# A change to a kernel

A Trainium2 kernel in Tile. Each change is traced through the code before it is run; then its result is given, and at the end why.

## The inputs

From the reference program:

~~~python
D_MODEL = 1024
BATCH = 1
SEQ = 1024
DEPTH = 1
PLE_DIM = 256
HEAD_DIM = 64
FOX_HEADS = 8
SB_HEADS = 8
FOX_WIDTH = FOX_HEADS * HEAD_DIM
SB_WIDTH = SB_HEADS * HEAD_DIM
D_FF = 2816
Q_BLOCK = 128
EPS = 1e-6
FORGET_BIAS_INIT = 2.0
IN_SIZES = (FOX_WIDTH, FOX_WIDTH, FOX_WIDTH, FOX_HEADS, SB_WIDTH, SB_WIDTH, SB_WIDTH, D_MODEL, D_MODEL)
IN_WIDTH = 3 * FOX_WIDTH + FOX_HEADS + 3 * SB_WIDTH + 2 * D_MODEL
kernel_name = "hybrid_fox_stickbreak_macaron_ple"
_drawn_inputs = setup_inputs
def setup_inputs(seed: int = 0) -> dict:
    key = jax.random.key(seed)
    ks = jax.random.split(key, 24)
    def w(k, shape, fan_in):
        return jax.random.normal(k, shape, jnp.float32) * (fan_in ** -0.5)
    def gain(k, shape):
        return 1.0 + 0.05 * jax.random.normal(k, shape, jnp.float32)
    L = DEPTH
    return {
        "x": jax.random.normal(ks[0], (BATCH, SEQ, D_MODEL), jnp.float32),
        "p": jax.random.normal(ks[1], (DEPTH, BATCH, SEQ, PLE_DIM), jnp.float32),
        "ffn1_norm": gain(ks[2], (L, D_MODEL)),
        "ffn1_w_gate": w(ks[3], (L, D_MODEL, D_FF), D_MODEL),
        "ffn1_w_up": w(ks[4], (L, D_MODEL, D_FF), D_MODEL),
        "ffn1_w_down": w(ks[5], (L, D_FF, D_MODEL), D_FF),
        "mix_norm": gain(ks[6], (L, D_MODEL)),
        "w_in": w(ks[7], (L, D_MODEL, IN_WIDTH), D_MODEL),
        "forget_bias": FORGET_BIAS_INIT + 0.1 * jax.random.normal(ks[8], (L, FOX_HEADS), jnp.float32),
        "q_norm": gain(ks[9], (L, HEAD_DIM)),
        "k_norm": gain(ks[10], (L, HEAD_DIM)),
        "w_branch_fox": w(ks[11], (L, FOX_WIDTH, D_MODEL), FOX_WIDTH),
        "w_branch_sb": w(ks[12], (L, SB_WIDTH, D_MODEL), SB_WIDTH),
        "w_out": w(ks[13], (L, D_MODEL, D_MODEL), D_MODEL),
        "ffn2_norm": gain(ks[14], (L, D_MODEL)),
        "ffn2_w_gate": w(ks[15], (L, D_MODEL, D_FF), D_MODEL),
        "ffn2_w_up": w(ks[16], (L, D_MODEL, D_FF), D_MODEL),
        "ffn2_w_down": w(ks[17], (L, D_FF, D_MODEL), D_FF),
        "ple_norm": gain(ks[18], (L, D_MODEL)),
        "w_ple_gate": w(ks[19], (L, D_MODEL, D_MODEL), D_MODEL),
        "w_ple_proj": w(ks[20], (L, PLE_DIM, D_MODEL), PLE_DIM),
    }
def setup_inputs(seed=0):
    import zlib
    import numpy as np
    out = dict(_drawn_inputs(seed))
    spreads = {}
    factors = {'ffn1_norm': 2.688,
     'forget_bias': 33.536,
     'q_norm': 7.221,
     'k_norm': 7.121,
     'ffn2_norm': 3.37,
     'ple_norm': 56.208}
    for name, (base, spread) in spreads.items():
        noise = np.random.default_rng([zlib.crc32(name.encode()), seed]).standard_normal(out[name].shape)
        drawn = base * np.exp(spread * noise) if base else spread * noise
        out[name] = __import__('jax').numpy.asarray(drawn.astype(out[name].dtype))
    for name, factor in factors.items():
        out[name] = (out[name] * factor).astype(out[name].dtype)
    return out
~~~

## The kernel

This version passes the check below. Parts that the changes do not touch are left out, as marked.

~~~python
from contextlib import ExitStack
from itertools import chain as seq, islice
import types
import concourse.bass as bass
import concourse.tile as tile
from concourse import mybir
from concourse._compat import with_exitstack
from concourse.masks import make_identity
F32 = mybir.dt.float32
F32R = mybir.dt.float32r
BF16 = mybir.dt.bfloat16
AF = mybir.ActivationFunctionType
ALU = mybir.AluOpType
AX = mybir.AxisListType
NOSYNC = mybir.DependencyInfo(mybir.DependencyClass.NoSync, mybir.DependencyReason.DATA)
P = 128
S = 1024
D = 1024
FF = 2816
KD = D // P
NT = S // P
NF = FF // 256
HD = 64
NH = 8
# ... lines 25 to 32 stand in the diff
    ctx: ExitStack,
    tc: tile.TileContext,
    x, p, ffn1_norm, ffn1_w_gate, ffn1_w_up, ffn1_w_down, mix_norm, w_in, forget_bias,
    q_norm, k_norm, w_branch_fox, w_branch_sb, w_out, ffn2_norm, ffn2_w_gate, ffn2_w_up,
    ffn2_w_down, ple_norm, w_ple_gate, w_ple_proj, out,
):
    nc = tc.nc
    cp = ctx.enter_context(tc.tile_pool(name="const", bufs=1))
    st = ctx.enter_context(tc.tile_pool(name="stats", bufs=4))
    sb = ctx.enter_context(tc.tile_pool(name="sb", bufs=2))
    pp = ctx.enter_context(tc.tile_pool(name="pp", bufs=2, space=bass.MemoryType.PSUM))
    dp = ctx.enter_context(tc.tile_pool(name="dram", bufs=1, space=bass.MemoryType.DRAM))
    uid = [0]
    def nm(s):
        uid[0] += 1
        return f"{s}_{uid[0]}"
    def slot(tag, shape, dt=F32):
        pad = -shape[-1] % 16
        t = sb.tile([*shape[:-1], shape[-1] + pad], dt, tag=tag, bufs=BUFS[tag], name=nm(tag))
        return t[:, :, :shape[-1]] if pad else t
    def stat(shape, tag, bufs=4):
        return st.tile(shape, F32, tag=tag, bufs=bufs, name=nm(tag))
    ring = [0, 0, 0]
    def bank(tag):
        return pp.tile([P, 512], F32, tag=tag, bufs=PSUM[tag], name=nm("ps"))
# ... lines 58 to 67 left out
    def order(key, ins):
        prev = last.get(key)
        if prev is not None and not manual[0]:
            tc.add_manual_dep(ins.ins, prev.ins.name, NOSYNC, reason="order")
# ... lines 72 to 74 left out
    def run(steps):
        for _ in steps:
            pass
    def weave(steps, side):
        done = 0
        for _ in steps:
            done += 1
            for call in side.pop(done, ()):
                call()
        assert not side
    def split(hi, lo, src, eng_hi, eng_lo, ordered=False):
        a = nc.scalar.copy(hi, src) if eng_hi is nc.scalar else eng_hi.tensor_copy(hi, src)
        b = eng_lo.tensor_sub(lo, src, f(hi))
        if ordered:
            order("act" if eng_hi is nc.scalar else "dve", a)
            order("dve", b)
    def wload(pieces, nk, n, tags=("WH", "WL"), eng_lo=nc.gpsimd):
        return wsplit(wraw_load(pieces, nk, n), nk, n, tags, eng_lo)
    def wraw_load(pieces, nk, n, tag="RAW"):
# ... lines 94 to 100 left out
    def wsplit(raw, nk, n, tags=("WH", "WL"), eng_lo=nc.gpsimd):
# ... lines 102 to 107 left out
    def wlow(raw, hi, nk, n, tag, eng_lo=nc.gpsimd):
# ... lines 109 to 113 left out
        for part in parts:
            ins = eng_lo.tensor_sub(lo[part], raw[part], f(hi[part]))
            if eng_lo is nc.gpsimd:
                order("wl", ins)
        return lo
    def kp(w):
# ... lines 120 to 136 left out
    def norm_begin(X, gain, first=None):
        if first is None:
            gB = slot("PT", [P, D])
# ... lines 140 to 142 left out
        return {"x": X, "g": gB, "hi": slot("H", [P, KD, 512], F32R), "lo": slot("H", [P, KD, 512], F32R), "h": {}, "r": {}}
    def combo_begin(X, gain, first=None, row=False):
        if first is None:
            gB = slot("PT", [P, D])
            if row:
# ... lines 148 to 150 left out
            return {"x": X, "g": gB, "h": {}, "r": {}, "B": [slot("H", [P, 2, 4, 512], F32R) for _ in range(2)]}
        return {"x": X, "g": first["g"], "h": {}, "r": {}}
    def spread(gB):
        ones = slot("T", [1, P])
        nc.vector.memset(ones[:], 1.0)
        banks = [bank("sc") for _ in range(2)]
# ... lines 157 to 161 left out
    def busy(n):
        if not zero:
            zero.append(slot("T", [P, 512], BF16))
# ... lines 165 to 167 left out
        for _ in range(n):
            pe(nc.tensor.matmul(ps[:], zero[0][:, 0:P], zero[0][:], start=True, stop=True))
    def norm_pre(N, t, tag="PT"):
# ... lines 171 to 183 left out
    def norm_mul(N, t):
        nc.vector.scalar_tensor_tensor(N["h"][t][:], N["x"][:, t, :], N["r"].pop(t)[:], N["g"][:], ALU.mult, ALU.mult)
# ... lines 186 to 190 left out
    def norm_post(N, t, new_bank):
        h = N["h"][t]
        cs = slice(t * P, (t + 1) * P)
        for b in range(2):
            v = turn(h, b, new_bank())
            if "B" in N:
                split(N["B"][b][:, 0, :, cs], N["B"][b][:, 1, :, cs], v, nc.scalar, nc.vector)
# ... lines 198 to 200 left out
    def norm_high(N, t, new_bank):
# ... lines 202 to 204 left out
        for b in range(2):
            nc.scalar.copy(N["B"][b][:, 0, :, cs], N["v"][t][b])
    def norm_low(N, t):
        cs = slice(t * P, (t + 1) * P)
        for b, v in enumerate(N["v"].pop(t)):
            nc.vector.tensor_sub(N["B"][b][:, 1, :, cs], v, f(N["B"][b][:, 0, :, cs]))
    def posts(N, at, new_bank):
        side = {}
        for t, i in enumerate(at):
            side.setdefault(i, []).append(lambda t=t: norm_post(N, t, new_bank))
# ... lines 215 to 217 left out
    def finished(X, dst, half, t):
        row = half * 512 + t * P
        nc.sync.dma_start(dst[row:row + P, :], X[half][:, t, :])
    def products(F, rest=()):
        F.load(2)
        for i in range(2):
            F.plain(1, 0, (i,))
            for q in rest[i:i + 1]:
# ... lines 226 to 253 left out
    def up_begin(N, X, gain, F, i):
        if i == 3:
            N.append(combo_begin(X[0], gain))
            N.append(combo_begin(X[1], None, N[0]))
        elif i == 6:
            F.load(0)
    def up_step(N, X, dst, F, i, t):
        if i == 4:
            finished(X, dst, 0, t)
            norm_stat(N[0], t, ("WL", "WL", "WL", "WH")[t])
        elif i == 5:
            norm_mul(N[0], t)
        elif i == 6:
            finished(X, dst, 1, t)
            if t == 3:
                norm_post(N[0], 2, ps1)
            norm_stat(N[1], t, ("PT", "PT", "WH", "KL")[t])
# ... lines 271 to 291 left out
    HOMES = {"12": "X", 3: ("T",) * 4, 5: "H", 6: "H", 7: "X", 4: "X"}
    UP_TAGS = {"raw": {0: ("RAW", "RAW"), 1: ("WH", "WH"), 2: ("RAW", "RAW"), 3: ("WH", "WH"), 4: ("KH", "KL")}, "sum": {1: "WH", 2: "KL", 3: "KL"}, "w": ("Q", "Q", "KH", "KH"), "hl": ("WL", "WL", "WL", "KL") + ("PT",) * 4 + ("WL", "WL", "WL", "PT"), "B": HOMES}
# ... lines 294 to 303 left out
    def make_down(wdown, hid, chunks, scale, sum_tags):
# ... lines 305 to 311 left out
        def wd_block(c, k, dh, tags):
            out = []
            for (j0, j1), tag in zip(pairs(c), tags):
                t = slot(tag, [P, 2, 512])[:, 0:j1 - j0, :]
                nc.sync.dma_start(t, wdown[k][:, j0:j1, dh * 512:dh * 512 + 512])
                out.append(t)
# ... lines 318 to 332 left out
        def load_hid(c, i, held=None):
            raw = A_[c, i] = []
            tags = (("GF", "RN"), ("KH", "KL"), ("Q", "Q"))[(7 * c + i) % 3]
            for (j0, j1), tag in zip(pairs(c), tags):
                if held is not None and j1 == chunks[c][1]:
# ... lines 338 to 340 left out
                raw.append(t)
            if held is not None:
                raw.append(held)
        def operand(c, i, which, k, src):
            if (c, i) not in OP:
                OP[c, i] = slot("H", [P, 2, 4, 512], F32R), slot("H", [P, 2, 4, 512], F32R)
# ... lines 347 to 350 left out
        def prep(c, i):
            wt = D_[c, *((0, 0), (1, 0), ("t2",), ("t1",), (1, 1), (0, 1), (1, 0))[i]]
            for which, src in ((1, wt), (0, A_.pop((c, i), ()))):
# ... lines 354 to 356 left out
            if c + 1 < len(chunks):
                if i == 3:
                    wd_block(c + 1, 0, 0, ("WH", "WH"))
                    wd_block(c + 1, 1, 0, (("RAW", "RAW"), ("WL", "WL"))[(c + 1) % 2])
                elif i == 5:
                    wd_block(c + 1, 0, 1, ("T", "T"))
                    wd_block(c + 1, 1, 1, ("T", "T"))
            if c and i < 2 or i in (3, 4):
                wd_sums(c, (1, 2, None, 3, 4)[i])
        def product(c, i, X):
# ... lines 367 to 370 left out
            act, wt = OP.pop((c, i))
# ... lines 372 to 379 left out
            def evict(t):
                xs = X[half][:, t, d * 512:d * 512 + 512]
# ... lines 382 to 393 left out
    def make_up(N, src, nm_, tags, first_fn, first_done=None, over=None):
        B = {}
        W, hls, E = {}, {}, {}
        turns = {"hl": 0, "t": 0}
        def cyc(key, tags):
            turns[key] += 1
            return tags[(turns[key] - 1) % len(tags)]
        def load(n):
            W[n] = {"r": [slot(t, [P, 4, 256]) for t in tags["raw"].get(n, (("WH", "WH"), ("KH", "KL"))[n % 2])]}
            for kh in range(2):
                nc.sync.dma_start(W[n]["r"][kh][:], src(n)[:, 4 * kh:4 * kh + 4, :])
        def part(n, m):
            r = W[n]["r"]
            one, two = slice(0, P), slice(P, 256)
            if m in (6, 7):
                return W[n]["s"][:, 7 - m]
            return {1: r[0][:, :, one], 5: r[0][:, :, two], 2: r[1][:, :, one], 3: r[1][:, :, one], 4: r[1][:, :, two]}[m]
        def plain(f_, half, parts=(0, 1), out=True):
# ... lines 412 to 415 left out
            for kh in parts:
                hl, rb = hls[0, ((1, 2), (5, 4))[f_][kh]], B[("12", 3)[kh]] if half else N[0]["B"][kh]
# ... lines 418 to 423 left out
        def silu(f_, half):
            if 0 not in E:
                E[0] = [slot(t, [P, 2, 512]) for t in ("GF", "RN")]
            nc.scalar.activation(E[0][f_][:, half, :], bank_of.pop("plain")[:], first_fn)
            if first_done is not None and half:
                first_done(0, f_, E[0][f_])
        def sums(n, eng=nc.gpsimd):
            W[n]["s"] = slot(tags["sum"].get(n, "RAW"), [P, 2, 4, P])
            a11, a21, a22, s3, s2 = part(n, 1), part(n, 5), part(n, 4), part(n, 7), part(n, 6)
# ... lines 433 to 435 left out
        def last_sum(n, eng=nc.gpsimd):
            eng.tensor_sub(part(n, 2), part(n, 2), part(n, 6))
        def prep(n, m):
            if m == (2 if n == 3 else 1) and n > 2:
                sums(n, nc.vector if n == 3 else nc.gpsimd)
            k = turns["hl"]
            turns["hl"] += 1
            tag = tags["hl"][k] if k < len(tags["hl"]) else ("WL", "WL", "WL", "Q", "Q", "PT")[k % 6]
            hl = hls[n, m] = slot(tag, [P, 2, 4, P], F32R)
            split(hl[:, 0], hl[:, 1], part(n, m), nc.scalar, nc.vector)
            if m == 2 and n > 2:
                last_sum(n)
            if m == 3:
                if n + 2 < nm_:
                    load(n + 2)
                elif over is not None:
                    over(n + 2 - nm_)
        bank_of = {}
        def product(n, m):
# ... lines 455 to 459 left out
            hl = hls.pop((n, m))
# ... lines 461 to 466 left out
        def rhs(m, b, k):
            return right(B[m], b, k)
        def home(m):
            tag = tags["B"][m]
# ... lines 471 to 473 left out
        def pieces(m, a, cs):
            t = B[m]
# ... lines 476 to 478 left out
        def put(m, cs, src, low=True):
            for (ks, hi), (_, lo) in zip(pieces(m, 0, cs), pieces(m, 1, cs)):
# ... lines 481 to 488 left out
        def combo_a(q):
            h = N[1]["h"][q]
            cs = slice(q * P, (q + 1) * P)
            if q == 0:
                B[1], B[2] = N[0]["B"]
                B[3] = home(3)
                B["12"] = home("12")
# ... lines 496 to 501 left out
        def combo_t(q):
            cs = slice(q * P, (q + 1) * P)
            if q == 0:
                B[5] = home(5)
# ... lines 506 to 509 left out
            elif q % 2 == 0:
                C["t1"][q // 2] = slot(("RN", "GF")[q // 2], [P, 2, 4, P])
            w, t1 = C["w"][q], C["t1"][q // 2][:, q % 2]
            nc.vector.tensor_sub(t1, w[:, 0], f(B[1][:, 0, :, cs]))
            nc.vector.tensor_sub(t1, t1, f(B[1][:, 1, :, cs]))
            put(5, cs, t1, False)
        def combo_l(q):
            cs = slice(q * P, (q + 1) * P)
            t1 = C["t1"][q // 2][:, q % 2]
            for (ks, hi), (_, lo) in zip(pieces(5, 0, cs), pieces(5, 1, cs)):
# ... lines 520 to 524 left out
        def combo_s(q, m):
            cs = slice(q * P, (q + 1) * P)
            if q == 0:
                B[m] = home(m)
            put(m, cs, C["w"][q][:, 7 - m])
        def combo_d(q):
            cs = slice(q * P, (q + 1) * P)
            w = C["w"][q]
            nc.vector.tensor_sub(w[:, 0], f(B[2][:, 0, :, cs]), w[:, 1])
            nc.vector.tensor_add(w[:, 0], w[:, 0], f(B[2][:, 1, :, cs]))
        def combo_e(q):
            cs = slice(q * P, (q + 1) * P)
            if q == 0:
                B[4] = home(4)
# ... lines 539 to 551 left out
        return types.SimpleNamespace(a=combo_a, t=combo_t, l=combo_l, u=combo_u, s=combo_s, load=load, prep=prep, sums=sums, last_sum=last_sum, plain=plain, silu=silu, product=product, begin=begin, E=E, B=B, bank_of=bank_of)
    def ffn(N, wg, wu, wd, resid, hid, tags, entry, tail):
        wsrc = [kp(w[0]) for w in (wg, wu)]
# ... lines 555 to 560 left out
        def evict(n, m, ps):
            up, j = n % 2, n // 2
            if m == 1:
                E[n] = [slot(t, [P, 2, 512]) for t in (("GF", "RN"), ("Y", "Y"))[up]]
# ... lines 565 to 597 left out
        down = make_down(wdown, hid, [(0, 4), (4, 7), (7, 11)], 0.5, ("Y", "PT"))
        manual[0] = True
        with tc.manual_schedule():
            U.evict = evict
            entry(U)
            for s, (n, m) in enumerate(seqn):
# ... lines 604 to 607 left out
                if n % 2 and m == (4 if n == 1 else 3) and n < nm_ - 1:
                    hidden_sums(n, ("PT", "PT"))
                if s + LA < len(seqn):
                    if seqn[s + LA] == (nm_ - 2, 3):
                        down.wd_block(0, 0, 0, ("WH", "WH"))
                        down.load_hid(0, 0)
                if (n, m) == (nm_ - 1, 7):
                    down.wd_block(0, 1, 0, ("RAW", "RAW"))
                    down.load_hid(0, 1)
                    down.prep(0, 0)
                elif (n, m) == (nm_ - 1, 3):
                    down.wd_block(0, 0, 1, ("T", "T"))
                    down.wd_block(0, 1, 1, ("T", "T"))
            down.load_hid(0, 2)
            X = [slot("X", [P, 4, D]) for _ in range(2)]
            def load_resid(half):
                for t in range(4 * half, 4 * half + 4):
                    nc.sync.dma_start(X[half][:, t % 4, :], resid[t * P:(t + 1) * P, :])
            load_resid(0)
            steps = [(c, i) for c in range(len(down.chunks)) for i in range(7)]
            for s, (c, i) in enumerate(steps):
# ... lines 629 to 632 left out
                matmuls, evict_down = down.product(c, i, X)
                if s == 1:
                    load_resid(1)
                if s == 0:
# ... lines 637 to 640 left out
                    hidden_sums(nm_ - 1, ("KH", "KL"))
# ... lines 642 to 646 left out
                if final:
                    tail.begin(i, X)
                for t in range(4):
                    matmuls(t)
                    evict_down(t)
                    if final:
                        tail.step(i, t)
            tail.end()
        manual[0] = False
    def wload_nat(w, cols, tags=(("WH", "WL"), ("WH", "WL")), eng_lo=nc.gpsimd):
        n = sum(b - a for a, b in cols)
        return [wload([kp(w)[:, 4 * kh:4 * kh + 4, a:b] for a, b in cols], 4, n, tags[kh], eng_lo) for kh in range(2)]
    ALT = (("T", "GF"), ("T", "RN"))
# ... lines 660 to 662 left out
    NAT = (("WH", "WL"), ("WH", "WL"))
    def mix_nat(cols, tags):
        n = sum(b - a for a, b in cols)
        return [wload([kp(win)[:, 4 * kh:4 * kh + 4, a:b] for a, b in cols], 4, n, tags[kh]) for kh in range(2)]
    def nat_steps(ps, t, w, n, hT):
        i = 0
        for a, b in ((0, 0), (1, 0), (0, 1)):
            for k in range(KD):
                pe(nc.tensor.matmul(ps[:, :n], hT[t // 4](a, k)[:, (t % 4) * P:(t % 4 + 1) * P], w[k // 4][b][:, k % 4, :n], start=(i == 0), stop=(i == 23)))
                i += 1
                yield 0.109
    def feat_steps(ps, half, w):
        i = 0
        for a, b in ((0, 0), (0, 1), (1, 0)):
            for k in range(KD):
                pe(nc.tensor.matmul(ps[:], w[a][:, k, :], hT[half](b, k), start=(i == 0), stop=(i == 23)))
                i += 1
                yield 0.216
    loads = []
    def add_load(cell, fn):
        cell["i"] = len(loads)
        loads.append([cell, fn])
    def weights(cell, ahead=2):
        for i in range(cell["i"] + ahead):
            if i < len(loads) and loads[i][1] is not None:
# ... lines 688 to 695 left out
    def v_units(col, extra, cell, new_bank=fill_bank):
        n = 256 + extra
        add_load(cell, lambda: mix_nat([(col, col + n)], NAT))
        def unit(t):
            weights(cell)
            if t == 0:
                cell["v"] = slot("X", [P, NT, 4, P], F32R)
            ps = new_bank()
            yield from nat_steps(ps, t, cell["w"], n, hT)
# ... lines 705 to 710 left out
    def fox_qk_units(pair, cell, tags=NAT, sq_tag="PT", new_bank=fill_bank):
        add_load(cell, lambda: mix_nat([(FQ + pair * P, FQ + pair * P + P), (FK + pair * P, FK + pair * P + P)], tags))
        def unit(t):
            weights(cell)
            if t == 0:
                cell["n"] = [slot("RN", [P, 4, 2, 2, HD]) for _ in range(2)]
                cell["ss"] = [stat([P, 4, 4], "qkss", 4) for _ in range(2)]
            half, q = divmod(t, 4)
            ps = new_bank()
            yield from nat_steps(ps, t, cell["w"], 256, hT)
# ... lines 721 to 725 left out
            nc.vector.reduce_sum(cell["ss"][half][:, q, :], sq[:].rearrange("p (g d) -> p g d", g=4), axis=AX.X)
# ... lines 727 to 733 left out
    def new_stacks():
        return slot("Q", [P, S], F32R), slot("KH", [P, S], F32R), slot("KL", [P, S], F32R)
    def fill_stacks(stacks, ps, cs, gain=None):
        Q, KH, KL = stacks
        a, b = slice(0, HD), slice(HD, P)
        if gain is None:
            nc.scalar.copy(KH[:, cs], ps[:])
            nc.vector.tensor_sub(KL[:, cs], ps[:], f(KH[:, cs]))
        else:
            nc.scalar.activation(KH[:, cs], ps[:], AF.Copy, scale=gain[:])
            nc.vector.scalar_tensor_tensor(KL[:, cs], ps[:], gain[:], f(KH[:, cs]), ALU.mult, ALU.subtract)
        for dst, src in ((Q[a, cs], KH[a, cs]), (Q[b, cs], KL[a, cs]), (KH[a, cs], KH[b, cs]), (KL[a, cs], KL[b, cs])):
            nc.sync.dma_start(f(dst), f(src))
    def fox_stack_units(cell, hh, out_cell, new_bank=fill_bank, pause=1.5):
        def unit(half):
# ... lines 749 to 753 left out
            for q in range(4):
                pe(nc.tensor.transpose(ps[:, q * P:(q + 1) * P], N[:, q, hh].rearrange("p s d -> p (s d)"), identf[:]))
                yield 0.109
            fill_stacks(out_cell["st"], ps, cs, gqk)
            yield pause
        return [(0.436 + pause, unit(0)), (0.436 + pause, unit(1))]
    def sb_stack_units(head, out_cell):
        c0 = head * HD
        add_load(out_cell, lambda: wload([kp(win)[:, :, SQ + c0:SQ + c0 + HD], kp(win)[:, :, SK + c0:SK + c0 + HD]], KD, P))
        def unit(half):
# ... lines 764 to 767 left out
            yield from feat_steps(ps, half, out_cell["w"])
            fill_stacks(out_cell["st"], ps, slice(half * 512, half * 512 + 512))
        return [(24 * 0.216, unit(0)), (24 * 0.216, unit(1))]
    def g_units(m, new_bank=fill_bank):
        cell = {}
        add_load(cell, lambda: wload([kp(win)[:, :, GFOX + m * P:GFOX + m * P + P]], KD, P))
        def unit(half):
            ps = new_bank()
            yield from feat_steps(ps, half, weights(cell))
            g = slot("PT", [P, 512])
# ... lines 778 to 780 left out
    def p_units(d, pT, new_bank):
        cell = {}
        add_load(cell, lambda: wload([kp(w_ple_proj[0])[:, :, d * 512:d * 512 + 512]], 2, 512))
        def fetch():
            weights(cell, 1)
            for k in range(2):
                pT[k] = slot("RAW", [P, S])
                nc.sync.dma_start(pT[k][:], p[0, 0, k * P:(k + 1) * P, :])
            return
            yield
        def operand(k):
            if k == 0:
                pT["t"] = slot("X", [P, 2, 2, S], F32R)
            split(pT["t"][:, k, 0, :], pT["t"][:, k, 1, :], pT[k][:], nc.scalar, nc.vector)
            return
            yield
        def unit(t):
# ... lines 798 to 800 left out
            for a, b in ((0, 0), (1, 0), (0, 1)):
                for k in range(2):
                    pe(nc.tensor.matmul(ps[:], pT["t"][:, k, a, t * P:(t + 1) * P], w[b][:, k, :], start=(n == 0), stop=(n == 5)))
                    n += 1
                    yield 0.216
            if t % 2 == 0:
                cell["o"] = slot("PT", [P, 2, 512])
# ... lines 808 to 813 left out
    def forget_logs(wk):
# ... lines 815 to 829 left out
            nc.vector.tensor_scalar(acc, acc, 2.0 / (2 * i + 1), None, ALU.add)
        nc.vector.tensor_mul(acc, acc, s)
        nc.vector.scalar_tensor_tensor(y, y, 0.0, acc, ALU.min, ALU.subtract)
        run = wk[:, 5, :].rearrange("p (a b) -> p a b", a=NT)
        nc.vector.tensor_copy(run[:, 0, :], lfs[:, 0, :])
        for i in range(1, NT):
            nc.vector.tensor_add(run[:, i, :], run[:, i - 1, :], lfs[:, i, :])
        return run
    def forget_sums(run):
        to = slot("GF", [P, 2, P])
        tri, ones = to[:, 0, :], to[:, 1, :]
        nc.gpsimd.memset(ones, 1.0)
        nc.gpsimd.affine_select(tri, ones, [[1, P]], ALU.is_ge, 0.0, base=0, channel_multiplier=-1)
        ps = [bank("sc"), bank("sc")]
        for i in range(NT):
            o = ps[i // 4][0:NH, (i % 4) * P:(i % 4 + 1) * P]
            if i:
                pe(nc.tensor.matmul(o, run[:, i - 1, :], ones, start=True, stop=False))
            pe(nc.tensor.matmul(o, lfs[:, i, :], tri, start=(i == 0), stop=True))
        fs = slot("PT", [NH, 2, 512])
        for i in range(2):
            nc.scalar.activation(fs[:, i, :], ps[i][0:NH, :], AF.Copy, scale=-1.0)
        nc.sync.dma_start(fd[:], fs[:].rearrange("p a b -> p (a b)"))
    def seg(n):
        return (1, n) if n <= 512 else (2, n // 2)
# ... lines 855 to 870 stand in the diff
            T = slot("T", [P, S])
            if fox:
                m = stat([P, 3], "m")
                l = stat([P, 1], "l")
                fb = step["fb"]["t"]
                nc.gpsimd.tensor_add(T[:, d0:n], fb[:, d0:n], mask_fox[:])
# ... lines 877 to 883 stand in the diff
                pe(nc.tensor.matmul(ps[:, :w], q, KH[:, c0:c1], start=True, stop=False))
                pe(nc.tensor.matmul(ps[:, :w], q, KL[:, c0:c1], start=False, stop=True))
                if fox:
                    for x0, x1, add in ((c0, min(c1, d0), fb), (max(c0, d0), c1, T)):
                        if x0 < x1:
                            nc.vector.tensor_tensor_reduce(T[:, x0:x1], add[:, x0:x1], ps[:, x0 - c0:x1 - c0], -1.0, m[:, nm_ - 1:nm_] if nm_ else 3e38, ALU.add, ALU.min, m[:, nm_:nm_ + 1])
                            nm_ += 1
                else:
                    nc.scalar.activation(G[:, c0:c1], ps[:, :w], AF.Sigmoid, scale=-(HD ** -0.5))
                    nc.scalar.activation(T[:, c0:c1], ps[:, :w], AF.Sigmoid, scale=HD ** -0.5)
            if fox:
                nc.scalar.activation(T[:, :n], T[:, :n], AF.Exp, bias=m[:, nm_ - 1:nm_], scale=-1.0, accum_out=l[:])
                nc.vector.reciprocal(l[:], l[:])
                nc.gpsimd.tensor_mul(T[:, :n], T[:, :n], l[:].broadcast_to([P, n]))
            else:
                nc.gpsimd.affine_select(T[:, d0:n], T[:, d0:n], [[-1, P]], ALU.is_ge, 0.0, base=-1, channel_multiplier=1)
                def part(kp, T=T, G=G, n=n, d0=d0):
                    c0 = kp * 256
                    c1 = min(c0 + 256, n)
                    z0 = max(c0, 1)
                    if c1 == n:
                        z1 = max(d0, 1)
                        g = G[:, z1:n][:, ::-1]
                        scan(g, g, mask_sb[:, z1 - d0:P][:, ::-1], 1.0, ALU.mult, ALU.max)
                        if z0 < d0:
                            g = G[:, z0:d0][:, ::-1]
                            scan(g, g, g, G[:, d0:d0 + 1], ALU.mult, ALU.bypass)
                        c1 = n - 1
                    else:
# ... lines 913 to 924 stand in the diff
        hd = step["head"] % 4
        av = bank("av")
        pts = {}
        def transposes(kpair):
            width = 512 if kpair < c else 384
            ps = bank("pt")
            for kb in (2 * kpair, 2 * kpair + 1):
                for j in range(2):
                    if kb == 2 * c + 1 and j == 0:
                        continue
                    col = (kb % 2) * 256 + (j * P if kb < 2 * c + 1 else 0)
                    pe(nc.tensor.transpose(ps[:, col:col + P], step["pr"][j][:, kb * P:(kb + 1) * P], identf[:]))
            pt = slot("PT", [P, 2, 512], F32R)
            high = nc.scalar.copy(pt[:, 0, :width], ps[:, :width])
            low = nc.vector.tensor_sub(pt[:, 1, :width], ps[:, :width], f(pt[:, 0, :width]))
            if not step["fox"]:
                order("dve", low)
                order("act", high)
            pts[kpair] = pt
        def values(kpair):
            pt = pts[kpair]
            mm = []
            for kb in (2 * kpair, 2 * kpair + 1):
                for b in range(2):
                    c0 = (kb % 2) * 256
                    if kb < 2 * c + 1:
                        mm.append((av[:, 0:256], v2[:, kb, hd, :], pt[:, b, c0:c0 + 256]))
                    else:
                        mm.append((av[:, P:256], v2[:, kb, hd, :], pt[:, b, c0:c0 + P]))
            if kpair == c:
                mm = [mm[0], mm[2], mm[3], mm[1]]
            for i, (o, lh, r) in enumerate(mm):
                pe(nc.tensor.matmul(o, lh, r, start=(kpair == c and i == 0), stop=(kpair == 0 and i == 3)))
        def turn_and_scan(kpair):
            transposes(kpair)
            pop()
            pop((step["id"], 2 - kpair))
# ... lines 962 to 971 stand in the diff
        values(0)
        Y = step["y"]
        hh = step["head"] % 2
        ys = Y["t"][hh * HD:(hh + 1) * HD, c * 256:(c + 1) * 256]
        nc.scalar.copy(ys, av[HD:P, :256])
        nc.vector.tensor_add(ys, av[0:HD, :256], ys)
        if hh == 1 and c == 3 and step["last"] is False:
            nc.sync.dma_start(yd[Y["idx"]], Y["t"][:])
    FOX_PAIRS = [2, 3, 0, 1]
    mx = {}
    NG = 6
    def mix_start():
        mx["v"], mx["qk"] = {}, {}
        mx["u1"] = v_units(FV + 256, NH, mx["v"], wide_bank)
        tags = (("T", "Y"), ("T", "Y"))
        mx["u2"] = fox_qk_units(FOX_PAIRS[0], mx["qk"], tags, "KH", wide_bank)
        q0 = FOX_PAIRS[0] * P
        pieces = [[kp(win)[:, 4 * kh:4 * kh + 4, a:a + n] for a, n in cols] for cols in (((FV + 256, 256 + NH),), ((FQ + q0, P), (FK + q0, P))) for kh in range(2)]
        raws = {}
        N, Xs = [], []
        def gate_out(n, i, e):
            nc.sync.dma_start(gd[2 * n + i].rearrange("p (h n) -> p h n", h=2), e[:])
        def load_qk(i):
            if i == 0:
                raws["qk"] = [wraw_load(pieces[2 + kh], 4, 256, ("KH", "KL")[kh]) for kh in range(2)]
        cycle = ("WL", "WL", "WL", "Q", "Q", "PT")
        hl = ["WL", "WL", "WL", "KL"] + ["PT"] * 4 + ["WL", "WL", "WL", "PT"]
        hl += [cycle[k % 6] for k in range(12, 7 * NG - 6)] + ["WL", "WH", "WH", "Q"]
        tags_g = {"raw": UP_TAGS["raw"], "sum": UP_TAGS["sum"], "w": UP_TAGS["w"], "hl": hl, "t1": "X",
                  "B": {"12": "H", 3: "H", 5: ("Y", "Y", "PT", "PT"), 6: ("T",) * 4, 7: "X", 4: "X"}}
        F = make_up(N, lambda n: kp(win)[:, :, GFOX + n * 256:GFOX + n * 256 + 256], NG, tags_g, AF.Sigmoid, gate_out, load_qk)
        E = F.E
        def evict(n, m, ps):
            if m == 1:
                E[n] = [slot(t, [P, 2, 512]) for t in ("GF", "RN")]
            e1, e2 = E[n]
            if m == 1:
                nc.scalar.copy(e1[:, 0, :], ps[:])
            elif m == 6:
                nc.scalar.copy(e1[:, 1, :], ps[:])
            elif m == 7:
                nc.scalar.copy(e2[:, 1, :], ps[:])
                nc.vector.tensor_add(e2[:, 1, :], e2[:, 1, :], F.bank_of[n, "d"][:])
                nc.scalar.activation(e2[:, 1, :], e2[:, 1, :], AF.Sigmoid)
            elif m == 2:
                nc.vector.tensor_add(e1[:, 0, :], e1[:, 0, :], ps[:])
            elif m == 3:
                nc.vector.tensor_add(e1[:, 1, :], e1[:, 1, :], ps[:])
                nc.scalar.activation(e1[:], e1[:], AF.Sigmoid)
                gate_out(n, 0, e1)
            elif m == 4:
                nc.scalar.activation(e2[:, 0, :], ps[:], AF.Sigmoid)
                gate_out(n, 1, e2)
        F.evict = evict
        def begin(i, X):
            if not Xs:
                Xs.extend(X)
            up_begin(N, X, mix_norm[0], F, i)
        def end():
# ... lines 1031 to 1033 left out
            for s, (n, m) in enumerate(seqn):
# ... lines 1035 to 1038 left out
                if s == L - 16:
                    raws["v"] = [wraw_load(pieces[kh], 4, 256 + NH, "PT") for kh in range(2)]
                elif s == L - 5:
                    mx["v"]["w"] = [wsplit(raws["v"][kh], 4, 256 + NH, ("T", "WL")) for kh in range(2)]
# ... lines 1043 to 1046 left out
            B0, B1 = N[0]["B"], (F.B["12"], F.B[3])
            hT.extend([lambda a, k: B0[k // 4][:, a, k % 4, :], lambda a, k: B1[k // 4][:, a, k % 4, :]])
            for _, g in mx["u1"]:
                run(g)
        return types.SimpleNamespace(begin=begin, step=lambda i, t: up_step(N, Xs, xd, F, i, t), end=end)
    def attention():
        fox_pairs = FOX_PAIRS
        vf1, vf0, vs0, vs1 = mx["v"], {}, {}, {}
        qk = [mx["qk"]] + [{} for _ in range(3)]
        stacks = [{} for _ in range(16)]
# ... lines 1057 to 1060 left out
        def run_all(units):
            for _, g in units:
                run(g)
        def mix(u, v):
            k = len(v) // len(u)
            r = []
            for i, a in enumerate(u):
                r.append(a)
# ... lines 1069 to 1077 left out
        wk = slot("KL", [P, 6, NT * NH])
        sums = forget_logs(wk)
        run_all(p0[:1] + u2)
        forget_sums(sums)
        f0 = fst(0, any_bank)
        run_all(f0[:1] + p0[1:7] + f0[1:] + p0[7:] + p1)
        qk1, vx = fox_qk_units(fox_pairs[1], qk[1]), v_units(FV, 0, vf0)
        uq2, g12 = fox_qk_units(fox_pairs[2], qk[2]), g_units(12)
        uq3, vy = fox_qk_units(fox_pairs[3], qk[3]), v_units(SV, 0, vs0)
        g13, s8, s9 = g_units(13), sst(8), sst(9)
        vz, s10, s11 = v_units(SV + 256, 0, vs1), sst(10), sst(11)
        s12, g14, s13 = sst(12), g_units(14), sst(13)
        s14, g15, s15 = sst(14), g_units(15), sst(15)
        fox_branch = fox_branch_units()
        f = [fst(h) for h in range(1, 8)]
        fill = [mix(f[0], qk1[:7]),
                qk1[7:] + vx[:1] + f[1][:1] + vx[1:4] + f[1][1:],
                mix(f[2], vx[4:] + uq2[:3]),
                uq2[3:] + g12[:1] + f[3][:1] + g12[1:] + f[3][1:],
                mix(f[4], uq3[:6]),
                uq3[6:] + vy[:1] + f[5][:1] + vy[1:4] + f[5][1:],
                mix(f[6], vy[4:] + g13[:1]),
                g13[1:] + s8,
                s9 + vz[:2],
                vz[2:5] + s10,
                vz[5:] + s11,
                s12 + g14[:1],
# ... lines 1105 to 1111 stand in the diff
                head = fox_pairs[h // 2] * 2 + h % 2
                fbs[h]["t"] = slot("GF", [P, S])
# ... lines 1114 to 1120 stand in the diff
                idx = fox_pairs[h // 2] if fox else 4 + (h - 8) // 2
                ys[h // 2] = {"t": slot("Y", [P, S]), "idx": idx}
            head = ys[h // 2]["idx"] % 4 * 2 + h % 2
            v = (vf1, vf0, vs0, vs1)[h // 4]
# ... lines 1125 to 1134 stand in the diff
                        gens.pop(0)
                    else:
                        state[1] += cost
            for c in range(4):
                y0, y1 = Y_AT.get((h, c), ((), ()))
                split_y(*y0)
                load_y(*y1)
                step = {"fox": fox, "c": c, "head": head, "st": stacks[h], "v": v, "y": ys[h // 2], "last": h == 15, "id": 4 * h + c}
# ... lines 1143 to 1155 stand in the diff
            cs = slice(half * 512, half * 512 + 512)
            split(yT[1][0][:, 3, cs], yT[1][1][:, 3, cs], yt[:, cs], nc.scalar, nc.vector)
    yT = []
    A = []
    Y_AT = {(14, 0): ((), range(4)), (14, 3): ((0, 1), (4, 5)), (15, 0): ((2, 3), (6,)), (15, 1): ((4, 5, 6), ())}
    Y_ = {}
    def load_y(*ks):
        for k in ks:
            if k == 0:
                Y_["t"] = slot("X", [P, 4, S])
            nc.sync.dma_start(Y_["t"][:, k % 4, :], yd[k])
    def split_y(*ks):
        for k in ks:
            g, i = divmod(k, 4)
            if i == 0:
                yT.append((slot("H", [P, 4, S], F32R), slot("H", [P, 4, S], F32R)))
            hi, lo = yT[g]
            split(hi[:, i, :], lo[:, i, :], Y_["t"][:, i, :], nc.scalar, nc.vector, True)
    def branch_steps(ps, g, m, half, w):
        i = 0
        for k in range(4):
            for a, b in ((0, 0), (0, 1), (1, 0)):
                pe(nc.tensor.matmul(ps[:], w[a][:, k, :], yT[g][b][:, k, half * 512:half * 512 + 512], start=(i == 0), stop=(i == 11)))
                i += 1
                yield 0.216
# ... lines 1181 to 1183 left out
    def fox_branch_units():
        cells = [{} for _ in range(5)]
        for m in range(5):
            add_load(cells[m], lambda m=m: wload([kp(w_branch_fox[0])[:, :, m * P:(m + 1) * P]], 4, P))
        def unit(m, half):
            if half == 0:
                A.append(slot(("Q", "KH", "KL", "Y", "GF")[m], [P, S]))
            a = A[m]
            ps = bank("pf")
            yield from branch_steps(ps, 0, m, half, weights(cells[m]))
            gated(a[:, half * 512:half * 512 + 512], ps, 0, m, half)
        return [(12 * 0.216, unit(m, half)) for m in range(5) for half in range(2)]
    X = [slot("X", [P, 4, D]) for _ in range(2)]
    N = []
    def first_entry(F):
        def load_x(t):
            nc.sync.dma_start(X[t // 4][:, t % 4, :], x[0, t * P:(t + 1) * P, :])
        load_x(0)
        nc.scalar.activation(stat([P, 1], "ss")[:], mhalf[:, 0:1], AF.Silu)
        N.append(combo_begin(X[0], ffn1_norm[0], row=True))
        N.append(combo_begin(X[1], None, N[0]))
# ... lines 1205 to 1212 left out
        for t in range(4):
            norm_stat(N[0], t, ("PT", "WL", "WL", "PT")[t], True)
# ... lines 1215 to 1224 left out
        norm_stat(N[1], 0, "Y")
        norm_low(N[0], 3)
        F.prep(0, 2)
        norm_stat(N[1], 1, "Y")
        F.plain(0, 0, (0,))
        norm_mul(N[1], 0)
        norm_stat(N[1], 2, "PT")
        norm_mul(N[1], 1)
        F.prep(0, 5)
        norm_stat(N[1], 3, "PT")
# ... lines 1235 to 1243 left out
    tags = {"raw": {1: ("KH", "KL")}, "sum": {}, "w": ("Q", "Q", "KH", "KL"), "hl": ("WL", "WL", "WL", "WH") + ("PT",) * 4 + ("WL", "WL", "WL", "PT"), "B": HOMES}
# ... lines 1245 to 1252 left out
    for m in range(5, KD):
        w = wload([kp(w_branch_fox[0])[:, :, m * P:(m + 1) * P]], 4, P)
        A.append(slot(("RN", "Q", "KH")[m - 5], [P, S]))
        for half in range(2):
            ps = bank(("sc", "sc", "sc", "pf", "pt", "pf")[2 * (m - 5) + half])
            run(branch_steps(ps, 0, m, half, w))
            gated(A[m][:, half * 512:half * 512 + 512], ps, 0, m, half)
    oproj = make_down(w_out[0].rearrange("(j k p) n -> k p j n", k=2, p=P), od, [(0, 4)], 1.0, ("WH", "PT"))
    Xm = [slot("X", [P, 4, D]) for _ in range(2)]
    gs = {}
    def load_gate(m):
        gs[m] = slot(("T", "T", "T", "T", "KL", "Q", "T", "T")[m], [P, 2, 512])
        nc.sync.dma_start(gs[m][:], gd[KD + m].rearrange("p (h n) -> p h n", h=2))
    load_gate(0)
    w = wload([kp(w_branch_sb[0])[:, :, 0:P]], 4, P)
    for m in range(KD):
        nw = None
        if m + 1 < KD:
            load_gate(m + 1)
            nw = wload([kp(w_branch_sb[0])[:, :, (m + 1) * P:(m + 2) * P]], 4, P)
        for t in range(2 * (m - 2), 2 * (m - 1)) if 1 < m < 6 else ():
            nc.sync.dma_start(Xm[t // 4][:, t % 4, :], xd[t * P:(t + 1) * P, :])
        if m == 4:
            oproj.wd_block(0, 0, 0, ("Y", "Y"))
        elif m == 6:
            oproj.prep(0, 0)
        elif m == 7:
            oproj.wd_block(0, 1, 0, ("RAW", "RAW"))
        g = gs[m]
        for half in range(2):
            ps = ps1()
            run(branch_steps(ps, 1, m, half, w))
# ... lines 1285 to 1288 left out
        if m % 2 and m < KD - 1:
            nc.sync.dma_start(od[m // 2, :, 1:3, :], g[:])
            block_sums(od[m // 2], gs[m - 1], g, ("PT", "PT"))
        w = nw
    N = []
    def second_entry(F):
        oproj.wd_block(0, 0, 1, ("T", "T"))
# ... lines 1296 to 1298 left out
        oproj.wd_block(0, 1, 1, ("WL", "WL"))
        s12 = block_sums(od[3], gs[6], gs[7], ("PT", "PT"), nc.vector)
# ... lines 1301 to 1322 left out
    PLE_W = (NAT + ALT, (("WH", "WL"), ("T", "GF"), ("T", "RN"), ("PT", "PT")))
    pl = {"w": {}, "raw": {}, "p": {}}
    def ple_load(d, qs):
        for q in qs:
            pl["raw"][d, q] = wraw_load([kp(w_ple_gate[0])[:, 2 * q:2 * q + 2, d * 512:d * 512 + 512]], 2, 512, ("Y", "RAW")[q // 2])
    def ple_split(d, qs):
        for q in qs:
            pl["w"][d, q] = wsplit(pl["raw"].pop((d, q)), 2, 512, PLE_W[d][q])
# ... lines 1331 to 1333 left out
    def ple_low(d, q):
        hi = pl["w"][d, q]
        pl["w"][d, q] = hi, wlow(pl["raw"].pop((d, q)), hi, 2, 512, PLE_W[d][q][1])
    def ple_p(d, g):
        r = pl["p"][d, g] = slot("KL", [P, 2, 512])
        nc.sync.dma_start(r[:], pd[g * 256:(g + 1) * 256, d * 512:d * 512 + 512].rearrange("(t q) n -> q t n", q=P))
    def ple_steps(d, t):
        if t % 2 == 0 and (d, t) != (1, 6):
            ple_p(*divmod(4 * d + t // 2 + 1, 4))
        o = slot(("Q", "KH")[t % 2], [P, 512])
        for c0, c1 in ((0, 256), (256, 384), (384, 512)) if (d, t) == (1, 7) else ((0, 512),):
# ... lines 1345 to 1348 left out
            for a, b in ((0, 0), (1, 0), (0, 1)):
                for k in range(KD):
                    pe(nc.tensor.matmul(ps, hT[t // 4](a, k)[:, (t % 4) * P:(t % 4 + 1) * P], pl["w"][d, k // 2][b][:, k % 2, cs], start=(i == 0), stop=(i == 23)))
                    i += 1
                    yield 0.216
            nc.scalar.activation(o[:, cs], ps, AF.Sigmoid)
            nc.vector.tensor_mul(o[:, cs], o[:, cs], pl["p"][d, t // 2][:, t % 2, cs])
            nc.vector.tensor_add(o[:, cs], o[:, cs], X[t // 4][:, t % 4, os])
            nc.sync.dma_start(out[0, t * P:(t + 1) * P, os], o[:, cs])
    def ple_start():
        nxt = []
        calls = {3: lambda: ple_load(0, (0, 1)), 4: lambda: ple_split(0, (0, 1)), 5: lambda: ple_load(0, (2, 3)), 6: lambda: ple_high(0, (2, 3))}
        def begin(i, X_):
            if i == 3:
                X.extend(X_)
                nxt.append(norm_begin(X_[0], ple_norm[0]))
                nxt.append(norm_begin(X_[1], ple_norm[0], nxt[0]))
            if i in calls:
                calls[i]()
        def step(i, t):
            if i == 4:
                norm_stat(nxt[0], t, ("PT", "PT", "KH", "KL")[t])
            elif i == 5:
                norm_mul(nxt[0], t)
            elif i == 6:
                if t == 3:
                    norm_post(nxt[0], 2, ps1)
                norm_stat(nxt[1], t, ("GF", "RN", "KH", "KL")[t])
# ... lines 1377 to 1382 left out
        def end():
            norm_mul(nxt[1], 2)
            norm_mul(nxt[1], 3)
            hT.extend(halves(nxt))
            ple_p(0, 0)
            side = posts(nxt[1], (8, 32, 56, 80), ps2)
            side[100] = [lambda: ple_load(1, (0, 1))]
            side[124] = [lambda: ple_load(1, (2, 3))]
            for i in range(4):
                side[148 + 11 * i] = [lambda i=i: ple_split(1, (i,))]
            weave(seq(*[ple_steps(0, t) for t in range(NT)]), side)
        return types.SimpleNamespace(begin=begin, step=step, end=end)
    X, hT = [], []
    tail = ple_start()
    ffn(N, ffn2_w_gate, ffn2_w_up, ffn2_w_down, xm, ad[1], UP_TAGS, second_entry, tail)
    for t in range(NT):
        run(ple_steps(1, t))
_INS = ["x", "p", "ffn1_norm", "ffn1_w_gate", "ffn1_w_up", "ffn1_w_down", "mix_norm", "w_in",
        "forget_bias", "q_norm", "k_norm", "w_branch_fox", "w_branch_sb", "w_out", "ffn2_norm",
        "ffn2_w_gate", "ffn2_w_up", "ffn2_w_down", "ple_norm", "w_ple_gate", "w_ple_proj"]
_OUTS = [((1, 1024, 1024), "float32")]
def kernel(**inputs):
    import numpy as _np
    import concourse.bacc as _bacc
# ... lines 1407 to 1413 stand in the diff
        arrays[f"in_{name}_dram"] = a
        args.append(nc.dram_tensor(f"in_{name}_dram", a.shape, _mybir.dt.from_np(a.dtype), kind="ExternalInput").ap())
    for i, (shape, dtype) in enumerate(_OUTS):
        dt = _mybir.dt.from_np(_np.dtype(dtype))
        args.append(nc.dram_tensor(f"out_{i}_dram", shape, dt, kind="ExternalOutput").ap())
    with _tile.TileContext(nc) as tc:
        tile_hybrid_decoder_layer(tc, *args)
    r = _run(nc, [arrays], core_ids=[0])
    got = tuple(r.results[0][f"out_{i}_dram"] for i in range(len(_OUTS)))
    return got[0]
~~~

## The check

Each version is built for the chip and then run in the instruction-level simulator with its race detector on. The run must end, and the outputs must be finite and agree with the reference within bounds. A version can fail by a data race, a semaphore race, a deadlock, NaN or inf, wrong values, a read of memory that it has not written, or a refusal by the build. The simulator fills memory that was never written with NaN and refuses most reads of bytes that still belong to an earlier tile. Tile gives a tile its slot at its first write; tiles of one tag take their slots in the order in which the code first writes them, while other ready work may be reordered; a deadlock over slots is found when the kernel is built.

## Change 1, to the kernel above

~~~diff
--- before.py
+++ after.py
@@ -25,8 +25,8 @@
 EPS = 1e-6
 BIG = 1e30
 PSUM = {"sc": 3, "pt": 2, "av": 1, "pf": 2}
-BUFS = {"X": 2, "H": 4, "RAW": 2, "WH": 3, "WL": 3, "T": 4, "GF": 2, "RN": 2,
-        "Q": 2, "KH": 2, "KL": 2, "Y": 2, "PT": 5}
+BUFS = {"X": 2, "H": 4, "RAW": 2, "WH": 3, "WL": 3, "T": 6, "GF": 2, "RN": 2,
+        "Q": 2, "KH": 2, "KL": 2, "Y": 2, "PT": 4}
 FQ, FK, FV, FL, SQ, SK, SV, GFOX, GSB = 0, 512, 1024, 1536, 1544, 2056, 2568, 3080, 4104
 @with_exitstack
 def tile_hybrid_decoder_layer(
@@ -855,16 +855,16 @@
     def scan(*args):
         order("dve", nc.vector.tensor_tensor_scan(*args))
     def pop(upto=None):
-        while pend and (upto is None or pend[0][:2] <= upto):
+        n = 1 + (len(pend) > 5)
+        while pend and (n if upto is None else pend[0][:2] <= upto):
             pend.pop(0)[2]()
-            if upto is None:
-                break
+            n -= 1
     pend = []
     def scores(step, fill):
         step["pr"] = []
         Q, KH, KL = step["st"]["st"]
         fox = step["fox"]
-        for i in (2 * step["c"], 2 * step["c"] + 1):
+        def row(i):
             n = (i + 1) * P
             na, w = seg(n)
             d0 = n - P
@@ -877,7 +877,7 @@
                 nm_ = 0
             else:
                 G = slot(("GF", "RN")[i % 2], [P, S])
-            for a in range(na):
+            for a in range(na) if fox else range(na - 1, -1, -1):
                 c0, c1 = a * w, (a + 1) * w
                 ps = bank("sc")
                 q = Q[:, i * P:(i + 1) * P]
@@ -913,12 +913,15 @@
                         g = G[:, z0:c1][:, ::-1]
                         scan(g, g, g, G[:, c1:c1 + 1], ALU.mult, ALU.bypass)
                     nc.gpsimd.tensor_mul(T[:, c0:c1], T[:, c0:c1], G[:, c0 + 1:c1 + 1])
-                part(step["c"])
-                pend.extend((step["id"], -kp, lambda kp=kp, part=part: part(kp)) for kp in range(step["c"] - 1, -1, -1))
+                pend.extend((step["id"], -kp, lambda kp=kp, part=part: part(kp)) for kp in range(step["c"], -1, -1))
                 pend.sort(key=lambda e: e[:2])
-                pop()
             step["pr"].append(T)
             fill()
+        for i in (2 * step["c"], 2 * step["c"] + 1):
+            pop((step["id"] - 2, 0))
+            pop()
+            row(i)
+            yield
     def apply(step, fill):
         c = step["c"]
         v2 = step["v"]["v"]
@@ -962,10 +965,12 @@
             fill()
         pop((step["id"], 1 - c))
         turn_and_scan(c)
+        yield
         for kpair in range(c - 1, -1, -1):
             turn_and_scan(kpair)
             if kpair + 2 <= c:
                 values(kpair + 2)
+            yield
         if c:
             values(1)
         fill()
@@ -1105,7 +1110,7 @@
                 g14[1:] + s13,
                 s14 + g15[:1],
                 g15[1:] + s15,
-                fox_branch[:7]]
+                fox_branch[:5]]
         fbs = [{} for _ in range(8)]
         def load_fb(h):
             if h < 8:
@@ -1114,7 +1119,7 @@
                 nc.sync.dma_start(fbs[h]["t"][:], fd[head].partition_broadcast(P))
         load_fb(0)
         ys = {}
-        prev = None
+        prev = []
         for h in range(16):
             fox = h < 8
             if h % 2 == 0:
@@ -1125,10 +1130,10 @@
             load_fb(h + 1)
             total = sum(u[0] for u in fill[h])
             state = [0.0, 0.0, 0]
-            share = (7 / 22, 4 / 22, 5 / 22, 6 / 22) if fox else (0.22, 0.2, 0.3, 0.28)
+            share = (0.27, 0.19, 0.27, 0.27)
             gens = [u[1] for u in fill[h]]
             def take(last=False):
-                state[0] += total * share[state[2]] / (7, 4, 5, 6)[state[2]]
+                state[0] += total * share[state[2]] / (6, 7, 4, 5)[state[2]]
                 while gens and (last or state[1] < state[0]):
                     cost = next(gens[0], None)
                     if cost is None:
@@ -1143,13 +1148,17 @@
                 if fox:
                     step["fb"] = fbs[h]
                 state[2] = c
-                scores(step, take)
-                if prev is not None:
-                    apply(prev, take)
-                prev = step
+                rows = scores(step, take)
+                turns = apply(prev.pop(0), take) if len(prev) == 2 else iter(())
+                next(rows)
+                run(islice(turns, (1, 2, 1, 1)[c]))
+                run(rows)
+                run(turns)
+                prev.append(step)
             take(True)
-        rest = seq(*[g for _, g in fox_branch[7:]])
-        apply(prev, lambda: run(islice(rest, 6)))
+        rest = seq(*[g for _, g in fox_branch[5:]])
+        for step in prev:
+            run(apply(step, lambda: run(islice(rest, 6))))
         run(rest)
         yt = ys[7]["t"]
         for half in range(2):
@@ -1407,7 +1416,7 @@
     import concourse.tile as _tile
     from concourse import mybir as _mybir
     from concourse.bass_utils import run_bass_kernel_spmd as _run
-    nc = _bacc.Bacc("TRN2", target_bir_lowering=False, num_devices=1, dynamic_dma_scratch_size=4096)
+    nc = _bacc.Bacc("TRN2", target_bir_lowering=False, num_devices=1, dynamic_dma_scratch_size=1024)
     arrays, args = {}, []
     for name in _INS:
         a = _np.ascontiguousarray(_np.swapaxes(inputs[name], 2, 3) if name == "p" else inputs[name])
~~~

### Trace

1. The diff in order.
   - `BUFS`: tag T goes from 4 to 6 slots, PT from 5 to 4, for the whole kernel.
   - `pop`: a bare call runs one entry, or two when more than five are pending; a bounded call runs every entry up to its bound.
   - `scores`: becomes a generator of two rows. Stick-breaking segments run from high to low, all scan parts are queued, and pops come before each row.
   - `apply`: gains yields.
   - `fox_branch` is cut at 5 instead of 7.
   - `prev` becomes a list holding two steps. The shares and divisors of `take` change, and rows interleave with turns.
   - The DMA scratch goes from 4096 to 1024.

2. Space. The net growth is one slot less the scratch saved, and the total is near the limit, so it is added up.
   - The widest T, WL and PT tiles are the 4 x 264 weight pieces, padded to 272: 4*272*4 = 4352 B. `raws["v"]` uses PT, and its `wsplit` uses `("T", "WL")`.
   - X 32768, H 65536, RAW 8192, WH 12288, WL 13056, T 26112, GF+RN 16384, Q+KH+KL 24576, Y 8192, PT 17408. The sum is 224512.
   - The partition holds 229376 B (224 KiB, as the Trainium skill's SBUF page states). Less 1024 of scratch, that leaves 3840 B for constants and stats.
   - The old figures leave 229376 - 4096 - 220160 = 5120 B. The growth is 1280 B.
   - The visible constants are the identity and two masks at 512 B each, plus small stats. Most of the constant lines are left out, so this stays a minor risk.

3. Does the smaller scratch break a DMA? The printed DMAs are all `nc.sync.dma_start`. The skill's DMA page ties the descriptor rings in SBUF to the gpsimd path only, so no printed DMA depends on the scratch.

4. T with a lag of two steps. The two steps in `prev` hold two `pr` tiles each, four in all. Row one of the new step takes a fifth. `next(rows)` is followed by the first turns, then row two takes the sixth before the old step is finished. Six slots cover it.

5. G slots. Rows alternate GF and RN, two slots each. Each row starts with `pop((step["id"] - 2, 0))`, which issues every part of the step two back before a third tile of either tag is written. At most two steps hold G tiles. During the fox heads no G exists, and `fbs` use GF. Closed for the printed lines.

6. Is a scan part always issued before its transpose? `apply` has `pop((step["id"], 1 - c))` ahead of the first turn, and each turn pops up to 2 - kpair. Keys are -kp. For c = 3, the bound -2 covers kp 3 and 2. After turn 3, the bound -1 covers kp 1, and after turn 2, bound 0 covers kp 0. Parts precede their readers. Reversed segments are each written in full before a `part` runs, so chaining from `G[:, c1:c1+1]` still finds its value.

7. Does `yd` reach `load_y` in time? Step (13, 3) has id 55 and is applied during id 57, which is (14, 1). `yd[6]` is loaded at (15, 0), id 60. `yd[4]` and `yd[5]` are older and loaded at (14, 3). The fox rows are complete long before (14, 0). The order holds.

8. PT is the one tag that shrinks, and it is shared beyond attention. In `mix_start`, `tags_g` gives `"B": {... 5: ("Y", "Y", "PT", "PT") ...}`. B[5] is a [P, 2, 4, 512] operand of 16 KiB, made of four 4 KiB tiles, so two of them sit in PT. They are read by the m = 5 product of every later n, and so live until that product of n = 5.

9. Further PT tiles in the same phase: `if s == L - 16: raws["v"] = [wraw_load(..., "PT") for kh in range(2)]` takes two more. They are read only at `elif s == L - 5`, by `wsplit(raws["v"][kh], ...)`. From L-16 to L-5, four PT slots are therefore spoken for, provided B[5] is still live.

10. Is an `hl` tile in PT in that window too?
    - The list is 12 fixed entries, then `cycle[k % 6] for k in range(12, 36)`, then four more. PT falls at k = 17, 23, 29, 35.
    - The n = 0 pieces used by `plain` are m = 1, 2, 5, 4: four preps. The remaining five n at seven products each make 35, but m = 1 and m = 2 of n = 1 are issued before the loop, so L = 33 and product s in this window uses k = s + 6. `seqn` itself is left out; this count fits the 40 listed entries.
    - L-16 is 17, L-5 is 28. k = 29 is consumed at s = 23.
    - The cycle has six tiles (WL three, Q two, PT one), so the look-ahead is at most five, and prep of k = 29 comes at s = 18 or later, after the raw loads.

11. Is B[5] free by then? The last n begins at s = 24, so its m = 5 product comes after s = 23. The demand at k = 29 is B[5] two, `raws["v"]` two, `hl` one: five tiles. The old PT had exactly five slots; the new one has four.

12. Can the fifth tile get a slot?
    - The `split` that writes `hl` k = 29 needs a release. The B[5] tiles are released by a matmul issued later than the k = 29 product, in program order on TensorE.
    - The raw tiles are released by the `wsplit` at s = 28. That writes WL tiles, which by code order follow the `hl` WL tiles at k = 30 to 32. `tail.end()` also runs inside `with tc.manual_schedule()`, so nothing printed lets the split move ahead.
    - Each possible release is behind the product that waits for this tile. That is a cycle over slots, found at build.

13. Could it be only a late load rather than a cycle? If k = 29 were written before `raws["v"]`, the second raw load would wait for product s = 23, and that could resolve. It would need a look-ahead of six or more, which the six-tile cycle excludes: k + 6 reuses the tile still held. The question stays closed on the side of the cycle.

14. Other PT pressure. Both FFN lists hold `("PT",) * 4` while `combo_begin` puts the gain in PT, and `hidden_sums` takes `("PT", "PT")`. Whether these overlap depends on left-out lines, but none of them eases the finding.

15. Weighing. The attention rewrite traces clean in order, scans and T slots, and the space total probably fits. The PT cut leaves four slots where the gate projection needs five at once, on any schedule that keeps code order. The forecast is a slot deadlock reported when the kernel is built.

Verdict before the run: it deadlocks (chance of passing: 21 in 100).

### Result

The version deadlocked.

~~~text
DeadlockException: Deadlock detected!
Tile RAW_744_6080 (needed by I-6081, InstDMACopy from kernel.py::98) is waiting for a slot of tag 'RAW' of pool 'sb' (bufs=2); all of that tag's slots are held by RAW_690_5453, RAW_707_5587.
Tile PT_706_5569 (needed by I-5570, InstTensorCopy from kernel.py::86) is waiting for a slot of tag 'PT' of pool 'sb' (bufs=4); all of that tag's slots are held by PT_644_5034, PT_645_5035, PT_702_5534, PT_703_5536.
If the tiles on a line above must be live at the same time, raise bufs= for their tag or give some of them another tag.
  line 1428, in kernel: with _tile.TileContext(nc) as tc:
~~~

## Trying a fix

Steps 8 to 12 found this fault. `PT_644_5034` and `PT_645_5035` are the two B[5] tiles, `PT_702_5534` and `PT_703_5536` most likely `raws["v"]`, and `PT_706_5569` the `hl` tile written by I-5570 in `split`, line 86. The line above it, `RAW_744_6080`, is likely only work queued behind.

~~~diff
--- before.py
+++ after.py
@@ -1043,5 +1043,5 @@
                     F.prep(*seqn[s + 4])
                 if s == L - 16:
-                    raws["v"] = [wraw_load(pieces[kh], 4, 256 + NH, "PT") for kh in range(2)]
+                    raws["v"] = [wraw_load(pieces[kh], 4, 256 + NH, "T") for kh in range(2)]
                 elif s == L - 5:
                     mx["v"]["w"] = [wsplit(raws["v"][kh], 4, 256 + NH, ("T", "WL")) for kh in range(2)]
~~~

PT then holds B[5] and one `hl` tile: three of four. T holds B[6] in four of its six slots, so both raw loads fit; the later `wsplit` tiles wait for B[6], as they did with four slots. T is already 4352 B wide and PT falls to 4096 B, so the total drops by 1024 B. The risk is a second PT shortage in the other entries, whose lines are left out, or an untested fault in the attention interleave. Chance of passing: 66 in 100.

The patched version passed the check.

The run confirms that moving `raws["v"]` from PT to T removes the deadlock, and no second fault followed; the patched version was not run on a chip. It cures the fault and keeps the whole change. It gives up T's two spare slots in that window, which the `wsplit` high halves could have taken. That those tiles "wait for B[6]" was a guess at left-out order.

## Why change 1 failed

A tile gets its slot at its first write, and tiles of one tag are first written in code order, as the stated check says. When every holder can be released only by work behind the waiting tile's reader, no schedule that keeps that order can go on. Before the change, the fifth PT slot protected these lines.

On a chip. The build stops while the instructions are being ordered, so no program exists and nothing reaches a chip.

The trace in hindsight. Steps 8 to 12 decided it.

Steps 10, 11 and 13 rest partly on a guess, since the lines that build `seqn` are left out. The six-tile cycle by itself excludes a look-ahead of six, as steps 10 and 13 say, only if a piece is prepared before the product of the same step, and that order is not printed. The look-ahead is four: the diff of the fix prints `F.prep(*seqn[s + 4])` above `if s == L - 16`, so the conclusion of step 13 does not need the argument from the cycle. L = 33 needs 6 + 33 = 39 `hl` entries where 40 are listed, so the list permits that count without proving it.

The patched version fits, but it does not test step 2's exact total: among the printed tiles, PT no longer holds a 4352 B one, so the sum is 1024 B lower. Its pass bears out the outcome of steps 3 to 7 in the simulator. The trace named no second fault, and none showed. It did not foresee the RAW line.

To carry over. When a change takes a slot from a shared pool tag, list every user of that tag across the whole kernel, including tag lists in untouched phases, and count the tiles that the code order keeps live together. If the old count was exactly full, and every holder's release stands behind the reader of the waiting tile, the cut deadlocks. A cure is then to raise `bufs=` for the tag again, to move a tile to a tag with room, or to reorder the code so that a holder is released earlier.
